# A change to a kernel

A Trainium2 kernel in Tile for eight cores. Each change is traced through the code before it is run; then its result is given, and at the end why.

## The inputs

From the reference program:

~~~python
D_MODEL = 1024
BATCH = 1
SEQ = 512
DEPTH = 1
HEAD_DIM = 64
H_FOX = 8
H_DSA = 8
W_FOX = H_FOX * HEAD_DIM
W_DSA = H_DSA * HEAD_DIM
MIX_WIDTH = W_FOX + W_DSA
H_IDX = 8
D_IDX = 64
TOPK_MAX = 256
Q_BLOCK = 128
EPS = 1e-6
IN_WIDTHS = (
    W_FOX, W_FOX, W_FOX,
    H_FOX,
    W_FOX,
    W_DSA, W_DSA, W_DSA,
    H_IDX * D_IDX,
    D_IDX,
    H_IDX,
    W_DSA,
)
N_IN = sum(IN_WIDTHS)
IN_SPLITS = tuple(int(v) for v in np.cumsum(IN_WIDTHS)[:-1])
kernel_name = "hybrid_fox_dsa_adaln_block"
_drawn_inputs = setup_float32
def setup_float32(seed: int = 0) -> dict:
    key = jax.random.key(0)
    ks = jax.random.split(key, 10)
    f32 = jnp.float32
    x = jax.random.normal(ks[0], (BATCH, SEQ, D_MODEL), f32)
    c = jax.random.normal(ks[1], (BATCH, D_MODEL), f32)
    w_mod = jax.random.normal(ks[2], (DEPTH, D_MODEL, 3 * D_MODEL), f32) * (0.5 * D_MODEL ** -0.5)
    b_mod = jax.random.normal(ks[3], (DEPTH, 3 * D_MODEL), f32) * 0.02
    norm_gain = 1.0 + 0.05 * jax.random.normal(ks[4], (DEPTH, D_MODEL), f32)
    w_in = jax.random.normal(ks[5], (DEPTH, D_MODEL, N_IN), f32) * (D_MODEL ** -0.5)
    b_forget = jax.random.normal(ks[6], (DEPTH, H_FOX), f32) * 0.1
    w_out = jax.random.normal(ks[7], (DEPTH, MIX_WIDTH, D_MODEL), f32) * (MIX_WIDTH ** -0.5)
    final_gain = 1.0 + 0.05 * jax.random.normal(ks[8], (D_MODEL,), f32)
    return {"x": x, "c": c, "w_mod": w_mod, "b_mod": b_mod, "norm_gain": norm_gain,
            "w_in": w_in, "b_forget": b_forget, "w_out": w_out, "final_gain": final_gain}
def setup_float32(seed=0):
    import zlib
    import numpy as np
    out = dict(_drawn_inputs(seed))
    spreads = {}
    factors = {'b_mod': 3.366, 'norm_gain': 2.771, 'b_forget': 8.0}
    for name, (base, spread) in spreads.items():
        noise = np.random.default_rng([zlib.crc32(name.encode()), seed]).standard_normal(out[name].shape)
        drawn = base * np.exp(spread * noise) if base else spread * noise
        out[name] = __import__('jax').numpy.asarray(drawn.astype(out[name].dtype))
    for name, factor in factors.items():
        out[name] = (out[name] * factor).astype(out[name].dtype)
    return out
def setup_inputs():
    return {k: jnp.asarray(v).astype(jnp.bfloat16) for k, v in setup_float32(0).items()}
~~~

## The kernel

This version passes the check below.

~~~python
from contextlib import ExitStack
import numpy as np
import ml_dtypes
import concourse.bass as bass
from concourse import mybir
from concourse.libnrt import PhysicalAddress, get_dma_mask_from_physical, logical_to_physical_core_id
from concourse.masks import make_identity
bf = mybir.dt.bfloat16
f32 = mybir.dt.float32
AF = mybir.ActivationFunctionType
OP = mybir.AluOpType
AX = mybir.AxisListType
EIGHT = ("core_a", "core_b", "hbm")
GROUPS = [list(range(8))]
NEG = -1.0e30
FLOOR = -1.0e29
def input_shard_spec():
    return {
        "x": (None, EIGHT, None),
        "w_mod": (None, None, EIGHT),
        "w_out": (None, EIGHT, None),
    }
O_QA, O_KA, O_VA, O_F, O_GA = 0, 512, 1024, 1536, 1544
O_QB, O_KB, O_VB, O_QI, O_KI, O_WI, O_GB = 2056, 2568, 3080, 3592, 4104, 4168, 4176
def _tables():
    p = np.arange(128)
    sel = np.zeros((128, 2, 4, 8, 16), np.float32)
    for lane in p:
        r = lane % 64
        sel[lane, lane // 64, r // 16, :, r % 16] = 1.0
    r = p % 64
    s = 256 * (p // 64)[:, None] + np.arange(256)[None, :]
    mk = np.zeros((128, 8, 256), np.float32)
    for c in range(8):
        t = 128 * (r // 16) + 16 * c + (r % 16)
        mk[:, c] = np.where(s > t[:, None], NEG, 0.0) + -1e-20 * s
    slope = 2.0 ** (-(np.arange(8) + 1.0))
    al = np.zeros((2, 1040 + 4096), np.float32)
    for h in range(8):
        for b in range(4):
            c = 16 + (h * 4 + b) * 32
            al[:, c : c + 16] = 2.0 ** (-(h + 1.0))
    k = np.arange(512)
    al[0, 1040:] = np.tile(256 * (k // 256), 8)
    al[1, 1040:] = np.tile(k % 256, 8)
    return (
        sel.reshape(128, 1024).astype(ml_dtypes.bfloat16),
        mk.reshape(128, 2048),
        al.astype(ml_dtypes.bfloat16),
    )
WARM0, WARM1, WARM2, WARM3, WARM4, WARM5, WARM6 = 5, 2, 4, 3, 0, 2, 6
def kernel(tc, ins, outs):
    nc = tc.nc
    sel_np, mk_np, al_np = _tables()
    d_sel = nc.inline_tensor(sel_np, "t_sel")
    d_mk = nc.inline_tensor(mk_np, "t_mk")
    d_al = nc.inline_tensor(al_np, "t_al")
    out = outs[0][0]
    with tc.tile_pool(name="sb", bufs=1) as sb, tc.tile_pool(
        name="ps", bufs=1, space=bass.MemoryType.PSUM
    ) as ps, tc.manual_schedule(), ExitStack() as stack:
        def psum(name, tag="mm", bufs=2, dtype=f32):
            return ps.tile([128, 512], dtype, tag=tag, bufs=bufs, name=name)
        def crit(name):
            return psum(name, "c", 1)
        def big(name):
            return psum(name, "big", 4)
        def sbt(shape, dtype, name, **kw):
            return sb.tile(list(shape), dtype, name=name, **kw)
        NSEM = 15
        used = iter(range(NSEM))
        def send(dst, src, pat, kind, stream, **kw):
            recv = cc.sems[next(used)]
            inc = cc.remote_dma_broadcast_einops(dst, src, remote_sem=recv, **{kind: pat}, **kw)
            cc.wait_inc(recv, inc, acquire=[dst])
        def exchange(dst, src, stream):
            send(dst, src.rearrange("d (s r) -> d s r", s=8), "H d S r -> S d H r", "rearrange", stream)
        def by_owner(ap):
            return ap.rearrange("d (s b i) -> d b s i", s=8, b=4)
        def nat(ap):
            return ap.rearrange("d (b s i) -> d b s i", s=8, b=4)
        xT = [sbt([128, 8, 256], bf, "xT%d" % h) for h in range(2)]
        xN = sbt([128, 8, 512], bf, "xN")
        modA = sbt([128, 8, 3], f32, "modA")
        ivA = sbt([128, 8, 4], bf, "ivA")
        RfA = sbt([128, 8, 64], f32, "RfA")
        qio = sbt([128, 8, 64], f32, "qio")
        woA = sbt([128, 8, 1024], bf, "woA")
        vbA = sbt([128, 8, 256], bf, "vbA")
        kbA = sbt([66, 8, 512], bf, "kbA")
        qbo = sbt([64, 8, 64], bf, "qbo")
        sgbo = sbt([128, 8, 64], bf, "sgbo")
        yao = sbt([128, 8, 64], bf, "yao")
        oN = sbt([128, 2, 2, 4, 256], bf, "oN")
        shared = [t[:] for t in (*xT, xN, modA, ivA, RfA, qio, woA, vbA, kbA, qbo, sgbo, yao, oN)]
        cc = stack.enter_context(tc.collective(replica_groups=GROUPS, shared_outs=shared, sems=NSEM))
        wi = ins["w_in"][0].rearrange("(k p) n -> p k n", p=128)
        Wq = sbt([128, 8, 136], bf, "Wq")
        Wa = sbt([128, 8, 128], bf, "Wa")
        Wv = sbt([128, 8, 129], bf, "Wv")
        Wb = sbt([128, 8, 256], bf, "Wb")
        xo = sbt([128, 512], bf, "xo")
        stc = sbt([8, 128], bf, "stc")
        st = sbt([32, 128], bf, "st")
        wm = sbt([128, 8, 384], bf, "wm")
        wms = ins["w_mod"][0].rearrange("(k p) n -> p k n", p=128)
        nc.sync.dma_start(out=wm[:, 0:4, :], in_=wms[:, 0:4, :])
        nc.scalar.dma_start(out=stc[:], in_=ins["c"][0].rearrange("(k p) -> k p", p=128))
        nc.sync.dma_start(out=xo[:], in_=ins["x"][0].rearrange("t (f c) -> (t f) c", f=2))
        nc.sync.dma_start(out=wm[:, 4:8, :], in_=wms[:, 4:8, :])
        nc.scalar.dma_start(out=st[0:8, :], in_=ins["norm_gain"][0].rearrange("(k p) -> k p", p=128))
        nc.scalar.dma_start(out=st[8:32, :], in_=ins["b_mod"][0].rearrange("(k p) -> k p", p=128))
        pid = nc.sync.partition_id()
        def load_w(dst, off, n=64):
            nc.sync.dma_start(out=dst, in_=wi[:, :, bass.ds(pid * n + off, n)])
        nc.sync.dma_start(out=Wq[:, :, 64:128], in_=wi[:, :, O_KI : O_KI + 64])
        load_w(Wq[:, :, 0:64], O_QI)
        zz = sbt([128, 512], bf, "zz")
        nc.vector.memset(zz[:], 0.0)
        dum = sbt([1, 4], f32, "dum")
        nc.scalar.activation(dum[:, 0:1], zz[0:1, 0:1], AF.Tanh)
        ident = sbt([128, 128], bf, "ident")
        make_identity(nc, ident[:])
        pidp = nc.gpsimd.partition_id()
        eps = sbt([128, 1], f32, "eps")
        nc.gpsimd.memset(eps[:], 1e-6)
        expo = sbt([128, 2], f32, "expo")
        nc.gpsimd.memset(expo[:, 0:1], -0.5)
        nc.gpsimd.memset(expo[:, 1:2], 0.5)
        i2f = sbt([128, 64], f32, "i2f")
        nc.vector.tensor_tensor(i2f[:], ident[:, 0:64], ident[:, 64:128], OP.add)
        i4 = sbt([128, 32], f32, "i4")
        nc.vector.tensor_reduce(i4[:], ident[:].rearrange("k (c m) -> k m c", c=4), AX.X, OP.add)
        pair = sbt([128, 4, 32], f32, "pair")
        nc.vector.tensor_copy(pair[:], i4[:].unsqueeze(1).broadcast_to([128, 4, 32]))
        c1 = sbt([4, 1], f32, "c1")
        nc.vector.tensor_copy(c1[:], ident[0:4, 2:3])
        c0 = sbt([4, 1], f32, "c0")
        nc.vector.tensor_scalar(c0[:], c1[:], -1.0, 1.0, OP.mult, OP.add)
        tm0 = sbt([128, 512], bf, "tm0")
        nc.gpsimd.memset(tm0[:], 1.0)
        nc.gpsimd.affine_select(
            tm0[:, 0:128], tm0[:, 0:128], pattern=[[1, 128]], compare_op=OP.is_ge, fill=0.0, base=0, channel_multiplier=-1
        )
        causal = sbt([128, 128], bf, "causal")
        nc.gpsimd.memset(causal[:], 0.0)
        nc.gpsimd.affine_select(
            causal[:], causal[:], pattern=[[-1, 128]], compare_op=OP.is_ge, fill=NEG, base=0, channel_multiplier=1
        )
        i2d = sbt([128, 128], f32, "i2d")
        tok = sbt([128, 2, 64], f32, "tok")
        nc.vector.tensor_copy(tok[:, 0, :], ident[:, 0::2])
        nc.vector.tensor_tensor(tok[:, 1, :], ident[:, 0::2], ident[:, 1::2], OP.add)
        nc.vector.tensor_copy(i2d[:].rearrange("k (t a) -> k t a", a=2), tok[:, 1, :].unsqueeze(2).broadcast_to([128, 64, 2]))
        swap = sbt([128, 2, 64], f32, "swap")
        nc.vector.tensor_copy(swap[:, 0, :], ident[:, 64:128])
        nc.vector.tensor_copy(swap[:, 1, :], ident[:, 0:64])
        qz = sbt([66, 16 + 1024], bf, "qz")
        po = [ps.tile([128, 512], f32, tag="o", bufs=1, name="po0")]
        def warm(n, t):
            for _ in range(n):
                nc.tensor.matmul(t[:], zz[:, 0:128], zz[:], start=True, stop=True)
        warm(WARM6, po[0])
        ptc = psum("ptc", dtype=bf)
        nc.tensor.transpose(ptc[:, 0:8], stc[:], ident[0:8, 0:8])
        cT = sbt([128, 8], f32, "cT")
        nc.vector.tensor_copy(cT[:], ptc[:, 0:8])
        th = sbt([128, 8], f32, "th")
        nc.scalar.activation(th[:], cT[:], AF.Tanh, scale=0.5)
        caf = sbt([128, 8], f32, "caf")
        nc.vector.scalar_tensor_tensor(caf[:], th[:], 1.0, cT[:], OP.add, OP.mult)
        ca = sbt([128, 8, 2], bf, "ca")
        nc.vector.tensor_copy(ca[:, :, 0], caf[:])
        nc.vector.tensor_tensor(ca[:, :, 1], caf[:], ca[:, :, 0], OP.subtract)
        pm = psum("pmod")
        def mod_part(k0):
            for k in range(k0, k0 + 4):
                for j in range(3):
                    nc.tensor.matmul(
                        pm[:, 2 * j : 2 * j + 2], wm[:, k, 128 * j : 128 * j + 128], ca[:, k, :],
                        start=k == 0 and j == 0, stop=k == 7 and j == 2,
                    )
        ptr = psum("ptr", dtype=bf)
        for j in range(4):
            nc.tensor.transpose(ptr[:, 128 * j : 128 * j + 128], xo[:, 128 * j : 128 * j + 128], ident[:])
        xto = sbt([128, 8, 64], bf, "xto")
        ptrv = ptr[:].rearrange("p (j t h) -> p h j t", j=4, h=2)
        sq = sbt([128, 512], bf, "sq")
        ssq = sbt([128, 1], f32, "ssq")
        nc.scalar.activation(sq[:], xo[:], AF.Square, accum_out=ssq[:])
        nc.vector.tensor_copy(xto[:, 0:4, :], ptrv[:, 0])
        nc.scalar.copy(xto[:, 4:8, :], ptrv[:, 1])
        warm(1, po[0])
        mod_part(0)
        mod_part(4)
        pss = crit("pss")
        nc.tensor.matmul(pss[:, 0:1], i2d[:], ssq[:], start=True, stop=True)
        mod = sbt([128, 3], f32, "mod")
        nc.vector.tensor_reduce(mod[:], pm[:, 0:6].rearrange("p (j l) -> p j l", l=2), AX.X, OP.add)
        send(modA[:], mod[:], "R p f -> S p R f", "repeat", "m")
        for h in range(2):
            send(xT[h][:], xto[:, 4 * h : 4 * h + 4, :].rearrange("p k t -> p (k t)"), "R p f -> S p R f", "repeat", "x")
        ms = sbt([128, 1], f32, "ms")
        nc.vector.tensor_scalar(ms[:], pss[:, 0:1], 1.0 / 1024, 1e-6, OP.mult, OP.add)
        warm(WARM1, po[0])
        pst = ps.tile([128, 512], bf, tag="big", bufs=4, name="pst")
        nc.tensor.transpose(pst[:, 0:32], st[:], ident[0:32, 0:32])
        stT = sbt([128, 32], f32, "stT")
        nc.vector.tensor_copy(stT[:], pst[:, 0:32])
        opb = sbt([128, 8], f32, "opb")
        nc.vector.tensor_scalar(opb[:], stT[:, 16:24], 1.0, None, OP.add)
        st2 = sbt([128, 2], f32, "st2")
        nc.gpsimd.tensor_tensor(st2[:], ms[:].broadcast_to([128, 2]), expo[:], OP.pow)
        warm(WARM0, po[0])
        Rf = RfA[:].rearrange("p r t -> p (r t)")
        mk = sbt([128, 256], f32, "mk")
        selt = sbt([128, 1024], bf, "selt")
        wo = sbt([128, 1024], bf, "wo")
        fg = sbt([128, 256], bf, "fg")
        bfg = sbt([128, 1], bf, "bfg")
        modc = sbt([128, 24], f32, "modc")
        nc.vector.tensor_scalar(modc[:].rearrange("p (r j) -> p r j", j=3), modA[:], 0.5, None, OP.mult)
        am = sbt([128, 8], f32, "am")
        nc.vector.tensor_tensor(am[:], modc[:, 8:16], opb[:], OP.add)
        nc.vector.tensor_tensor(am[:], am[:], stT[:, 0:8], OP.mult)
        sh = sbt([128, 8], f32, "sh")
        nc.vector.tensor_tensor(sh[:], modc[:, 0:8], stT[:, 8:16], OP.add)
        shl = sbt([128, 8, 4], bf, "shl")
        nc.vector.tensor_copy(shl[:, :, 0:3], sh[:].unsqueeze(2).broadcast_to([128, 8, 3]))
        xn = sbt([128, 512], bf, "xn")
        nc.vector.tensor_scalar(xn[:], xo[:], st2[:, 0:1], None, OP.mult)
        nc.vector.tensor_tensor(shl[:, :, 3], sh[:], shl[:, :, 0], OP.subtract)
        pso = big("pso")
        nc.tensor.matmul(pso[:, 0:64], st2[:, 0:1].broadcast_to([128, 128]), tok[:, 0, :], start=True, stop=True)
        pbi = psum("pbi")
        for kk in range(8):
            nc.tensor.matmul(pbi[0:4, 0:128], shl[:, kk, :], Wq[:, kk, 0:128], start=kk == 0, stop=kk == 7)
        WH = sbt([128, 8, 136], bf, "WH")
        WL = sbt([128, 8, 136], bf, "WL")
        inv4 = sbt([4, 512], bf, "inv4")
        b4 = sbt([4, 136], bf, "b4")
        xR = sbt([128, 8, 512], bf, "xR")
        xTo = sbt([128, 8, 2, 64], bf, "xTo")
        p1 = crit("p1")
        def xk(k):
            return xT[k // 4][:, :, 64 * (k % 4) : 64 * (k % 4) + 64]
        def heads(ap):
            return ap.rearrange("p (r t) -> p r t", r=8)
        def modulate(k, eng):
            src, dst = xN[:, :, 64 * k : 64 * k + 64], heads(xR[:, k, :])
            if eng is nc.scalar:
                eng.activation(dst, src, AF.Identity, scale=am[:, k : k + 1], bias=sh[:, k : k + 1])
            else:
                eng.tensor_scalar(dst, src, am[:, k : k + 1], sh[:, k : k + 1], OP.mult, OP.add)
        bh = sbt([4, 136], bf, "bh")
        bd = sbt([4, 136], f32, "bd")
        bh0 = sbt([4, 136], f32, "bh0")
        def fold(t, c, d):
            nc.vector.tensor_copy(bh[:, c:d], t[0:4, c:d])
            nc.vector.tensor_scalar(bh0[:, c:d], bh[:, c:d], c0[:], None, OP.mult)
            nc.vector.tensor_tensor(bd[:, c:d], t[0:4, c:d], bh[:, c:d], OP.subtract)
            nc.vector.scalar_tensor_tensor(b4[:, c:d], bd[:, c:d], c1[:], bh0[:, c:d], OP.mult, OP.add)
        for k in range(8):
            nc.scalar.activation(WH[:, k, 0:128], Wq[:, k, 0:128], AF.Copy, scale=am[:, k : k + 1])
            nc.vector.scalar_tensor_tensor(
                WL[:, k, 0:128], Wq[:, k, 0:128], am[:, k : k + 1], WH[:, k, 0:128], OP.mult, OP.subtract
            )
            if k == 1:
                sto = sbt([128, 64], f32, "sto")
                nc.vector.tensor_copy(sto[:], pso[:, 0:64])
                ivo = sbt([128, 4], bf, "ivo")
                nc.vector.tensor_copy(ivo[:], st2[:, 1:2].broadcast_to([128, 4]))
                gb16 = sbt([128, 8], bf, "gb16")
                nc.vector.tensor_tensor(ivo[:, 1:2], st2[:, 1:2], ivo[:, 0:1], OP.subtract)
                nc.vector.tensor_tensor(gb16[:], modc[:, 16:24], stT[:, 24:32], OP.add)
                nc.vector.tensor_copy(Wq[0:1, 0, 128:129], sto[0:1, 0:1])
                nc.sync.dma_start(out=Wq[:, :, 128:136], in_=wi[:, :, O_WI : O_WI + 8])
                send(RfA[:], sto[:], "R p t -> S p R t", "repeat", "st")
                send(ivA[:], ivo[:], "R p f -> S p R f", "repeat", "iv")
            if k == 2:
                xnto = sbt([128, 8, 64], bf, "xnto")
                ptnv = ptn[:].rearrange("p (j t h) -> p h j t", j=4, h=2)
                nc.vector.tensor_copy(xnto[:, 0:4, :], ptnv[:, 0])
            if k == 6:
                nc.scalar.copy(xnto[:, 4:8, :], ptnv[:, 1])
                nc.gpsimd.tensor_copy(xTo[:, :, 1, :], xTo[:, :, 0, :])
                send(xN[:], xnto[:].rearrange("p k t -> p (k t)"), "R p f -> S p R f", "repeat", "xn")
            nc.tensor.matmul(p1[:], WH[:, k, 0:128], xk(k), start=k == 0, stop=False)
            nc.tensor.matmul(p1[:], WL[:, k, 0:128], xk(k), start=False, stop=False)
            if k == 0:
                ptn = psum("ptn", dtype=bf)
                for j in range(4):
                    nc.tensor.transpose(ptn[:, 128 * j : 128 * j + 128], xn[:, 128 * j : 128 * j + 128], ident[:])
                for h in range(2):
                    xTf = xT[h][:].rearrange("p r f -> p (r f)").rearrange("p (b e k q i) -> p e q b k i", b=4, e=2, k=4, q=4)
                    nc.gpsimd.tensor_copy(
                        xTo[:, 4 * h : 4 * h + 4, 0, :].rearrange("p k (b i) -> p b k i", i=16),
                        xTf[:, bass.ds(pidp // 4, 1), bass.ds(pidp % 4, 1)].rearrange("p e q b k i -> p (e q b) k i"),
                    )
            if k == 5:
                pinv = psum("pinv")
                for r in range(8):
                    nc.tensor.matmul(
                        pinv[0:4, 64 * r : 64 * r + 64], ivA[:, r, :], ident[:, 0::2], start=True, stop=True
                    )
        nc.scalar.copy(inv4[:], pinv[0:4, :])
        fold(pbi, 0, 128)
        nc.tensor.matmul(p1[:], b4[:, 0:128], inv4[:], start=False, stop=True)
        pbw = psum("pbw")
        for kk in range(8):
            nc.tensor.matmul(pbw[0:4, 128:136], shl[:, kk, :], Wq[:, kk, 128:136], start=kk == 0, stop=kk == 7)
        aw = sbt([128, 8, 8], f32, "aw")
        nc.vector.tensor_tensor(aw[:], Wq[:, :, 128:136], am[:].unsqueeze(2).broadcast_to([128, 8, 8]), OP.mult)
        nc.vector.tensor_copy(WH[:, :, 128:136], aw[:])
        nc.vector.tensor_tensor(WL[:, :, 128:136], aw[:], WH[:, :, 128:136], OP.subtract)
        invo = sbt([4, 2, 64], bf, "invo")
        for a in range(2):
            nc.gpsimd.tensor_copy(
                invo[:, a].rearrange("o (b i) -> o b i", i=16),
                inv4[:].rearrange("o (b s i) -> o s b i", s=8, i=16)[:, bass.ds(pidp, 1)].rearrange("o s b i -> o (s b) i"),
            )
        qi = sbt([64, 512], f32, "qi")
        nc.scalar.copy(by_owner(qi[:]), nat(p1[0:64, :]))
        exchange(qio[64:128], qi[:], "qi")
        nc.scalar.copy(mk[0:1, 0:1], qi[0:1, 0:1])
        ki = sbt([128, 512], f32, "ki")
        nc.vector.tensor_tensor(ki[64:128, :], p1[64:128, :], Rf[64:128, :], OP.mult)
        fold(pbw, 128, 136)
        nc.scalar.copy(ki[0:64, :], ki[64:128, :])
        gr = []
        for h in range(2):
            pg = crit("pg") if h else big("pg")
            for j in range(4):
                nc.tensor.matmul(
                    pg[:, 128 * j : 128 * j + 128], gb16[:, 4 * h + j : 4 * h + j + 1].broadcast_to([128, 128]), ident[:],
                    start=True, stop=True,
                )
            gr.append(sbt([128, 512], bf, "gr", bufs=2))
            nc.scalar.copy(gr[h][:], pg[:])
        pw = psum("pw")
        for k in range(8):
            lhs = xTo[:, k].rearrange("p a t -> p (a t)")
            nc.tensor.matmul(pw[:, 0:8], lhs, WH[:, k, 128:136], start=k == 0, stop=False)
            nc.tensor.matmul(pw[:, 0:8], lhs, WL[:, k, 128:136], start=False, stop=False)
        nc.tensor.matmul(pw[:, 0:8], invo[:].rearrange("o a t -> o (a t)"), b4[:, 128:136], start=False, stop=True)
        nc.vector.tensor_copy(qio[0:64, 0:4, :], qio[64:128, 0:4, :])
        wown = sbt([128, 4], f32, "wown")
        for e in range(2):
            nc.vector.tensor_copy(wown[64 * e : 64 * e + 64], pw[64 * e : 64 * e + 64, e:8:2])
        modulate(0, nc.gpsimd)
        modulate(2, nc.scalar)
        modulate(3, nc.vector)
        Wd = sbt([128, 4, 64], f32, "Wd")
        for p_ in (2, 0, 3, 1):
            nc.gpsimd.tensor_scalar(Wd[:, p_, :], i2f[:], wown[:, p_ : p_ + 1], None, OP.mult)
        nc.sync.dma_start(out=mk[:], in_=d_mk[:, bass.ds(pid * 256, 256)])
        load_w(Wv[:, :, 0:64], O_VA)
        load_w(Wv[:, :, 64:128], O_VB)
        load_w(Wv[:, :, 128:129], O_F, n=1)
        nc.sync.dma_start(out=bfg[:], in_=ins["b_forget"][:, bass.ds(pid, 1)].broadcast_to([128, 1]))
        load_w(Wa[:, :, 0:64], O_QA)
        load_w(Wa[:, :, 64:128], O_KA)
        nc.sync.dma_start(out=wo[:], in_=ins["w_out"][0])
        for i, o in enumerate([O_QB, O_KB, O_GA, O_GB]):
            load_w(Wb[:, :, 64 * i : 64 * i + 64], o)
        nc.sync.dma_start(out=selt[:], in_=d_sel[:, :])
        nc.sync.dma_start(out=qz[64:66, :], in_=d_al[:, 0:1040])
        nc.sync.dma_start(out=kbA[64:66].rearrange("e h t -> e (h t)"), in_=d_al[:, 1040:5136])
        for q in range(4):
            nc.sync.dma_start(
                out=fg[32 * q : 32 * q + 32, :],
                in_=ins["final_gain"][None, 256 * q : 256 * q + 256].broadcast_to([32, 256]),
            )
        modulate(1, nc.gpsimd)
        rel = sbt([128, 4, 512], f32, "rel")
        tiles = {}
        order = (2, 0, 3, 1)
        for p_ in order:
            t = tiles[p_] = big("sc")
            u = slice(64 * (p_ // 2), 64 * (p_ // 2) + 64)
            nc.tensor.matmul(
                t[:], qio[u, 2 * p_ : 2 * p_ + 2, :].rearrange("d h r -> d (h r)"), ki[u, :], start=True, stop=True
            )
        psc = crit("psc")
        for i, p_ in enumerate(order):
            if i % 2:
                nc.scalar.activation(rel[:, p_, :], tiles[p_][:], AF.Relu)
            else:
                nc.vector.tensor_scalar(rel[:, p_, :], tiles[p_][:], 0.0, None, OP.max)
            if i == 0:
                modulate(4, nc.vector)
                modulate(5, nc.vector)
            if i == 2:
                modulate(6, nc.vector)
                modulate(7, nc.vector)
            for f in range(2):
                nc.tensor.matmul(
                    psc[64 * f : 64 * f + 64, 0:256], Wd[:, p_, :], rel[:, p_, 256 * f : 256 * f + 256],
                    start=i == 0, stop=i == 3,
                )
        nc.vector.memset(qz[0:64], 0.0)
        woS = sbt([128, 1024], bf, "woS")
        for h in range(2):
            nc.gpsimd.tensor_tensor(woS[:, 512 * h : 512 * h + 512], gr[h][:], wo[:, 512 * h : 512 * h + 512], OP.mult)
        mb0 = sbt([128, 128], bf, "mb0")
        nc.vector.tensor_scalar(mb0[:], mk[:, 0:128], FLOOR, NEG, OP.is_lt, OP.mult)
        sc = sbt([128, 256], f32, "sc")
        nc.vector.tensor_tensor(sc[:], psc[:, 0:256], mk[:], OP.add)
        vals = sbt([128, 128], f32, "vals")
        wk = sbt([128, 256], f32, "wk")
        state = dict(cur=sc, i=0)
        def rounds(n, fill=()):
            fill = list(fill)
            for _ in range(n):
                i = state["i"]
                nc.vector.max(vals[:, 8 * i : 8 * i + 8], state["cur"][:])
                if fill:
                    fill.pop(0)()
                if i < 15:
                    nc.vector.match_replace(wk[:], vals[:, 8 * i : 8 * i + 8], state["cur"][:], 2 * NEG)
                    state["cur"] = wk
                    if fill:
                        fill.pop(0)()
                state["i"] = i + 1
            assert not fill
        def proj(w, name):
            t = psum(name)
            for k in range(8):
                nc.tensor.matmul(t[:], w[:, k, :], xR[:, k, :], start=k == 0, stop=k == 7)
            return t
        va = sbt([128, 4, 64], bf, "va")
        vb = sbt([128, 4, 64], bf, "vb")
        pv = [psum("pv") for _ in range(2)]
        for t4 in range(4):
            o = 129 * (t4 % 2)
            for k in range(8):
                nc.tensor.matmul(
                    pv[t4 // 2][:, o : o + 129], xR[:, k, 128 * t4 : 128 * t4 + 128], Wv[:, k, :],
                    start=k == 0, stop=k == 7,
                )
        z = sbt([128, 4], f32, "z")
        for h in range(2):
            pvh = pv[h][:, 0:258].rearrange("p (a d) -> p a d", a=2)
            nc.scalar.activation(
                z[:, 2 * h : 2 * h + 2], pvh[:, :, 128], AF.Identity, bias=bfg[:]
            )
            nc.scalar.copy(va[:, 2 * h : 2 * h + 2], pvh[:, :, 0:64])
            nc.scalar.copy(vb[:, 2 * h : 2 * h + 2], pvh[:, :, 64:128])
        az = sbt([128, 4], f32, "az")
        nc.scalar.activation(az[:], z[:], AF.Abs)
        nc.scalar.activation(az[:], az[:], AF.Exp, scale=-1.0)
        nc.scalar.activation(az[:], az[:], AF.Ln, bias=1.0)
        rz = sbt([128, 4], f32, "rz")
        nc.scalar.activation(rz[:], z[:], AF.Relu, scale=-1.0)
        nlf = sbt([128, 4], f32, "nlf")
        nc.gpsimd.tensor_tensor(nlf[:], az[:], rz[:], OP.add)
        nlb = sbt([128, 2, 4], bf, "nlb")
        nc.gpsimd.tensor_copy(nlb[:, 0, :], nlf[:])
        nc.gpsimd.tensor_tensor(nlb[:, 1, :], nlf[:], nlb[:, 0, :], OP.subtract)
        nc.scalar.activation(dum[:, 1:2], zz[0:1, 0:1], AF.Exp)
        send(vbA[:], vb[:].rearrange("p a d -> p (a d)"), "R p f -> S p R f", "repeat", "vb")
        p2 = proj(Wa, "p2")
        qa = sbt([64, 512], bf, "qa")
        ka = sbt([64, 512], bf, "ka")
        nc.scalar.copy(ka[:], p2[64:128, :])
        nc.scalar.mul(qa[:], p2[0:64, :], 0.125)
        p3 = proj(Wb[:, :, 0:128], "p3")
        qb = sbt([64, 512], bf, "qb")
        nc.scalar.mul(by_owner(qb[:]), nat(p3[0:64, :]), 0.125)
        exchange(qbo[:], qb[:], "qb")
        kb = sbt([128, 512], bf, "kb")
        nc.scalar.copy(kb[64:128], p3[64:128, :])
        send(kbA[0:64], kb[64:128], "R p f -> S p R f", "repeat", "kb")
        send(woA[:], woS[:], "R p f -> S p R f", "repeat", "wo")
        pcu = crit("pcu")
        for i in range(4):
            n = 512 - 128 * i
            for e in range(2):
                nc.tensor.matmul(
                    pcu[:, 128 * i : 512], nlb[:, e, i : i + 1].broadcast_to([128, 128]), tm0[:, 0:n],
                    start=i == 0 and e == 0, stop=i == 3 and e == 1,
                )
        bcu = sbt([128, 512], f32, "bcu")
        nc.scalar.copy(bcu[:], pcu[:])
        fs = []
        for b in range(4):
            n = 128 * (b + 1)
            t = big("fs")
            nc.tensor.matmul(t[:, 0:n], qa[:, 128 * b : 128 * b + 128], ka[:, 0:n], start=True, stop=False)
            nc.tensor.matmul(t[:, n - 128 : n], ident[:], causal[:], start=False, stop=True)
            fs.append(t)
        ptA = sbt([128, 4, 512], bf, "ptA")
        fx = {}
        def fox1(b):
            n = 128 * (b + 1)
            lg = sbt([128, 512], f32, "lg", bufs=4)
            nm = sbt([128, 1], f32, "nm", bufs=4)
            nc.vector.tensor_tensor_reduce(lg[:, 0:n], fs[b][:, 0:n], bcu[:, 0:n], 1.0, NEG, OP.add, OP.max, nm[:])
            nmn = sbt([128, 1], f32, "nmn", bufs=4)
            nc.scalar.mul(nmn[:], nm[:], -1.0)
            pb = sbt([128, 512], bf, "pb", bufs=4)
            rs = sbt([128, 1], f32, "rs", bufs=4)
            nc.scalar.activation(pb[:, 0:n], lg[:, 0:n], AF.Exp, bias=nmn[:], accum_out=rs[:])
            fx[b] = pb, rs
        def fox2(b):
            pb, rs = fx[b]
            rc = sbt([128, 1], f32, "rc", bufs=4)
            nc.vector.reciprocal(rc[:], rs[:])
            dg = sbt([128, 128], bf, "dg", bufs=4)
            if b < 2:
                nc.gpsimd.tensor_scalar(dg[:], ident[:], rc[:], None, OP.mult)
            else:
                nc.scalar.activation(dg[:], ident[:], AF.Copy, scale=rc[:])
            fx[b] = pb, dg
        def fox3(b):
            n = 128 * (b + 1)
            pb, dg = fx[b]
            pt = crit("pt") if b % 2 else psum("pt")
            for j in range(b + 1):
                nc.tensor.matmul(
                    pt[:, 128 * j : 128 * j + 128], pb[:, 128 * j : 128 * j + 128], dg[:], start=True, stop=True
                )
            nc.scalar.copy(ptA[:, 0 : b + 1, 128 * b : 128 * b + 128], pt[:, 0:n].rearrange("p (j q) -> p j q", q=128))
        nc.gpsimd.tensor_copy(
            qz[0:64, 16:1040].rearrange("d (hb i) -> d hb i", i=32)[:, :, 0:16],
            qbo[:].rearrange("d h (b i) -> d (h b) i", i=16),
        )
        rounds(8)
        rounds(1, [lambda: fox1(0), lambda: fox1(1)])
        rounds(1, [lambda: fox1(2), lambda: fox1(3)])
        p4 = psum("p4")
        def p4_part(k0):
            for k in range(k0, k0 + 4):
                nc.tensor.matmul(p4[:], Wb[:, k, 128:256], xR[:, k, :], start=k == 0, stop=k == 7)
        p4_part(0)
        dl, dx = [], {}
        ptB = sbt([128, 4, 8, 4, 16], bf, "ptB")
        def dsa_mask(b, m_):
            n = 128 * (b + 1)
            t = dl[b]
            s0, s1 = selt[:, 128 * b : 128 * b + 128], selt[:, 512 + 128 * b : 640 + 128 * b]
            m = min(n, 256)
            nc.tensor.matmul(t[:, 0:m], s0, m_[:, 0:m], start=False, stop=n <= 256)
            if n > 256:
                nc.tensor.matmul(t[:, 256:n], s1, m_[:, 0 : n - 256], start=False, stop=True)
        for b in range(4):
            n = 128 * (b + 1)
            t = big("dl")
            for e in range(2):
                for p_ in range(4):
                    h = 2 * p_ + e
                    q0 = 16 + (h * 4 + b) * 32 - 16 * e
                    nc.tensor.matmul(
                        t[32 * p_ : 32 * p_ + 32, 0:n], qz[:, q0 : q0 + 32], kbA[:, h, 0:n],
                        start=e == 0, stop=False, tile_position=(0, 32 * p_),
                    )
            dl.append(t)
            if b == 0:
                dsa_mask(0, mb0)
        p4_part(4)
        rounds(1, [lambda: fox2(0), lambda: fox2(1)])
        rounds(1, [lambda: fox2(2), lambda: fox2(3)])
        g2 = sbt([128, 512], f32, "g2")
        g1 = sbt([128, 512], f32, "g1")
        sg = sbt([128, 512], bf, "sg")
        for b in range(4):
            fox3(b)
            if b == 2:
                nc.scalar.activation(g1[:], g1[:], AF.Copy, bias=1.0)
            if b == 1:
                nc.scalar.mul(by_owner(g2[:]), nat(p4[:]), 0.5)
                nc.scalar.activation(by_owner(g1[:]), nat(p4[:]), AF.Tanh, scale=0.5)
        warm(WARM2, po[0])
        nc.gpsimd.tensor_tensor(sg[:], g1[:], g2[:], OP.mult)
        exchange(sgbo[0:64], sg[64:128], "gb")
        def dsa_exp(b):
            n = 128 * (b + 1)
            t = dl[b]
            nm = sbt([128, 1], f32, "nmB", bufs=4)
            nc.vector.tensor_reduce(nm[:], t[:, 0:n], AX.X, OP.max, negate=True)
            pb = sbt([128, 512], bf, "pbB", bufs=4)
            rs = sbt([128, 1], f32, "rsB", bufs=4)
            nc.scalar.activation(pb[:, 0:n], t[:, 0:n], AF.Exp, bias=nm[:], accum_out=rs[:])
            dx[b] = pb, rs
        def dsa_diag(b, eng=nc.vector):
            pb, rs = dx[b]
            rc = sbt([128, 1], f32, "rcB", bufs=4)
            nc.vector.reciprocal(rc[:], rs[:])
            dg = sbt([128, 128], bf, "dgB", bufs=4)
            if eng is nc.scalar:
                eng.activation(dg[:], ident[:], AF.Copy, scale=rc[:])
            else:
                eng.tensor_scalar(dg[:], ident[:], rc[:], None, OP.mult)
            dx[b] = pb, dg
        def dsa_t(b, j0=0, j1=None):
            pb, dg = dx[b]
            pt = big("ptb") if j0 else psum("ptb")
            for j in range(j0, j1 or b + 1):
                nc.tensor.matmul(
                    pt[:, 128 * j : 128 * j + 128], pb[:, 128 * j : 128 * j + 128], dg[:], start=True, stop=True
                )
            return pt
        def dsa_put(b, pt, j0, j1, act):
            dst = ptB[:, j0:j1, :, b, :]
            src = pt[:, 128 * j0 : 128 * j1].rearrange("p (j h i) -> p j h i", h=8, i=16)
            if act:
                nc.scalar.copy(dst, src)
            else:
                nc.vector.tensor_copy(dst, src)
        def out_proj(g, y, w0, last):
            for p_ in range(4):
                for h in range(4):
                    nc.tensor.matmul(
                        po[g][32 * h : 32 * h + 32, 0:256], y(p_), woA[:, w0 + p_, 256 * h : 256 * h + 256],
                        start=False, stop=last and p_ == 3, tile_position=(0, 32 * h),
                    )
        rounds(13 - state["i"])
        rounds(1, [lambda: dsa_exp(0)])
        rounds(1)
        swp = swap[:].rearrange("p a b -> p (a b)")
        psw, psx = psum("psw"), psum("psx")
        nc.tensor.matmul(psw[:, 8:128], swp, vals[:, 0:120][:, ::-1], start=True, stop=True)
        def residual(g):
            for k in range(2):
                for h in range(4):
                    nc.tensor.matmul(
                        po[g][32 * h : 32 * h + 32, 128 * k : 128 * k + 128],
                        xTo[:, 2 * h + k, 0, 32 * g : 32 * g + 32], ident[:],
                        start=k == 0, stop=False, tile_position=(0, 32 * h),
                    )
        residual(0)
        rounds(1)
        nc.tensor.matmul(psx[:, 0:8], swp, vals[:, 120:128][:, ::-1], start=True, stop=True)
        pya = crit("pya")
        for j in range(4):
            nc.tensor.matmul(
                pya[0:64, 128 * j : 512], va[:, j, :], ptA[:, j, 128 * j : 512], start=j == 0, stop=j == 3
            )
        mg = sbt([128, 128], f32, "mg")
        nc.vector.scalar_tensor_tensor(mg[:, 8:128], vals[:, 8:128], FLOOR, psw[:, 8:128], OP.max, OP.max)
        nc.vector.scalar_tensor_tensor(mg[:, 0:8], vals[:, 0:8], FLOOR, psx[:, 0:8], OP.max, OP.max)
        thr = sbt([128, 1], f32, "thr")
        nc.vector.tensor_reduce(thr[:], mg[:], AX.X, OP.min)
        dsa_diag(0, nc.scalar)
        mb = sbt([128, 256], bf, "mb")
        nc.vector.tensor_scalar(mb[:], sc[:], thr[:], NEG, OP.is_lt, OP.mult)
        ya = sbt([64, 512], bf, "ya")
        yc = sbt([64, 512], f32, "yc")
        nc.scalar.copy(by_owner(yc[:]), nat(pya[0:64, :]))
        nc.gpsimd.tensor_tensor(ya[:], yc[:], sg[0:64], OP.mult)
        exchange(yao[0:64], ya[:], "ya")
        nc.gpsimd.tensor_copy(sgbo[64:128, 0::2, :], sgbo[0:64, 1::2, :])
        nc.gpsimd.tensor_copy(yao[64:128, 0::2, :], yao[0:64, 1::2, :])
        for b in (1, 3, 2):
            dsa_mask(b, mb)
        pt0 = dsa_t(0)
        po.append(crit("po1"))
        residual(1)
        warm(WARM3, psum("pwm"))
        def attend(g):
            py = big("py")
            for p_ in range(4):
                for e in range(2):
                    h = 2 * p_ + e
                    nj = 2 * g + 2
                    for j in range(nj):
                        b0 = max(j, 2 * g)
                        nc.tensor.matmul(
                            py[64 * e : 64 * e + 64, 32 * p_ + 16 * (b0 - 2 * g) : 32 * p_ + 32],
                            vbA[:, h, 64 * j : 64 * j + 64],
                            ptB[:, j, h, b0 : 2 * g + 2, :].rearrange("p b i -> p (b i)"),
                            start=j == 0, stop=j == nj - 1,
                        )
            yb = sbt([128, 4, 32], bf, "yb", bufs=2)
            nc.vector.tensor_tensor(
                yb[:], py[:, 0:128].rearrange("p (a r) -> p a r", a=4), sgbo[:, 0::2, 32 * g : 32 * g + 32], OP.mult
            )
            return yb
        fin = {}
        def finish_a(g):
            sq2 = sbt([128, 256], bf, "sq2", bufs=2)
            ssq2 = sbt([128, 1], f32, "ssq2", bufs=2)
            nc.scalar.activation(sq2[:], po[g][:, 0:256], AF.Square, accum_out=ssq2[:])
            pss2 = psum("pss2")
            nc.tensor.matmul(pss2[:, 0:1], pair[:].rearrange("k a r -> k (a r)"), ssq2[:], start=True, stop=True)
            fin[g] = pss2
        def finish_b(g):
            rms = sbt([128, 1], f32, "rms", bufs=2)
            nc.scalar.activation(rms[:], fin[g][:, 0:1], AF.Sqrt, scale=1.0 / 1024, bias=eps[:])
            rstd2 = sbt([128, 1], f32, "rstd2", bufs=2)
            nc.vector.reciprocal(rstd2[:], rms[:])
            on = sbt([128, 256], bf, "on", bufs=2)
            nc.vector.scalar_tensor_tensor(on[:], po[g][:, 0:256], rstd2[:], fg[:], OP.mult, OP.mult)
            fin[g] = on
        osem = {g: cc.sems[next(used)] for g in (0, 1)}
        def to_rank0(g):
            engines = [mybir.EngineType.Pool]
            if g:
                engines.append(mybir.EngineType.SP)
            for arm in tc.SwitchCoreId(engines):
                rank = arm.logical % 8
                phys = [logical_to_physical_core_id(arm.logical - rank + r, arm.node_id_4) for r in range(8)]
                to = PhysicalAddress.from_phys(phys[0], node_id=arm.node_id_4)
                mask = [get_dma_mask_from_physical(p, phys[0]) for p in phys]
                pieces = []
                for h in range(4):
                    for b in range(2):
                        p = 32 * h + 16 * b
                        dst = bass.Dst(oN[16 * rank : 16 * rank + 16, g, b, h, :], rid=to.rid, pnc=to.pnc, write_sem=osem[g].sem)
                        pieces.append(([fin[g][p : p + 16, :]], [dst]))
                cc.remote_dma_fused([bass.RemoteDMATransfer(dma_engine_mask=mask[rank], pieces=pieces)])
                if rank == 0 and g:
                    for w in range(2):
                        cc.wait_inc(osem[w], sum(m.bit_count() for m in mask), acquire=[oN[:, w]])
                        for b in range(2):
                            r0 = 256 * w + 128 * b
                            nc.sync.dma_start(out=out[r0 : r0 + 128, :], in_=oN[:, w, b].rearrange("p h f -> p (h f)"))
        dsa_exp(1)
        dsa_put(0, pt0, 0, 1, True)
        dsa_exp(3)
        dsa_exp(2)
        dsa_diag(1)
        dsa_diag(3)
        pt1 = dsa_t(1)
        warm(WARM4, big("pwm"))
        dsa_put(1, pt1, 0, 2, True)
        pt3 = dsa_t(3, 0, 2), dsa_t(3, 2, 4)
        dsa_diag(2)
        dsa_put(3, pt3[0], 0, 2, True)
        nc.scalar.activation(dum[:, 2:3], zz[0:1, 0:1], AF.Sqrt)
        dsa_put(3, pt3[1], 2, 4, False)
        pt2 = dsa_t(2)
        out_proj(0, lambda p_: yao[:, 2 * p_, 0:32], 0, False)
        dsa_put(2, pt2, 0, 3, False)
        yb0 = attend(0)
        out_proj(1, lambda p_: yao[:, 2 * p_, 32:64], 0, False)
        out_proj(0, lambda p_: yb0[:, p_, :], 4, True)
        yb1 = attend(1)
        finish_a(0)
        out_proj(1, lambda p_: yb1[:, p_, :], 4, True)
        finish_b(0)
        to_rank0(0)
        finish_a(1)
        finish_b(1)
        to_rank0(1)
~~~

## The check

Each version is built for the chip and then run in the instruction-level simulator with its race detector on. The run must end, and the outputs must be finite and agree with the reference within bounds. A version can fail by a data race, a semaphore race, a deadlock, NaN or inf, wrong values, a read of memory that it has not written, or a refusal by the build. The simulator fills memory that was never written with NaN and refuses most reads of bytes that still belong to an earlier tile. Tile gives a tile its slot at its first write; tiles of one tag take their slots in the order in which the code first writes them, while other ready work may be reordered; a deadlock over slots is found when the kernel is built. The race detector takes semaphore waits and drains, with what follows from them, as order. Queue order serves between TensorE's matmuls and transposes, except in the row-tile case below; on another engine it does not order a compute instruction's write after an earlier compute instruction's read, whatever the distance. It also counts as data races, when nothing orders them, two engines on one PSUM bank and 32-partition quadrant, reads included; two matmuls from different row tiles of one tiling mode into one bank and quadrant; and two Pool instructions in which different Q7 cores both read or both write the same 16 partitions, the cores being counted from each operand's start partition. A wait on an engine's compute instruction covers its earlier compute instructions. Most reads of SBUF or PSUM bytes last written under another tensor's name are refused, padding included.

## Change 1, to the kernel above

~~~diff
--- before.py
+++ after.py
@@ -82,7 +82,7 @@
         xT = [sbt([128, 8, 256], bf, "xT%d" % h) for h in range(2)]
         xN = sbt([128, 8, 512], bf, "xN")
         modA = sbt([128, 8, 3], f32, "modA")
-        ivA = sbt([128, 8, 4], bf, "ivA")
+        ivA = sbt([4, 8, 64], bf, "ivA")
         RfA = sbt([128, 8, 64], f32, "RfA")
         qio = sbt([128, 8, 64], f32, "qio")
         woA = sbt([128, 8, 1024], bf, "woA")
@@ -237,7 +237,7 @@
             nc.tensor.matmul(pbi[0:4, 0:128], shl[:, kk, :], Wq[:, kk, 0:128], start=kk == 0, stop=kk == 7)
         WH = sbt([128, 8, 136], bf, "WH")
         WL = sbt([128, 8, 136], bf, "WL")
-        inv4 = sbt([4, 512], bf, "inv4")
+        inv4 = ivA[:].rearrange("o r t -> o (r t)")
         b4 = sbt([4, 136], bf, "b4")
         xR = sbt([128, 8, 512], bf, "xR")
         xTo = sbt([128, 8, 2, 64], bf, "xTo")
@@ -276,8 +276,12 @@
                 nc.vector.tensor_copy(Wq[0:1, 0, 128:129], sto[0:1, 0:1])
                 nc.sync.dma_start(out=Wq[:, :, 128:136], in_=wi[:, :, O_WI : O_WI + 8])
                 send(RfA[:], sto[:], "R p t -> S p R t", "repeat", "st")
-                send(ivA[:], ivo[:], "R p f -> S p R f", "repeat", "iv")
             if k == 2:
+                pio = psum("pio")
+                nc.tensor.matmul(pio[0:4, 0:64], ivo[:], ident[:, 0::2], start=True, stop=True)
+                ivt = sbt([4, 64], bf, "ivt")
+                nc.vector.tensor_copy(ivt[:], pio[0:4, 0:64])
+                send(ivA[:], ivt[:], "R o t -> S o R t", "repeat", "iv")
                 xnto = sbt([128, 8, 64], bf, "xnto")
                 ptnv = ptn[:].rearrange("p (j t h) -> p h j t", j=4, h=2)
                 nc.vector.tensor_copy(xnto[:, 0:4, :], ptnv[:, 0])
@@ -297,15 +301,8 @@
                         xTo[:, 4 * h : 4 * h + 4, 0, :].rearrange("p k (b i) -> p b k i", i=16),
                         xTf[:, bass.ds(pidp // 4, 1), bass.ds(pidp % 4, 1)].rearrange("p e q b k i -> p (e q b) k i"),
                     )
-            if k == 5:
-                pinv = psum("pinv")
-                for r in range(8):
-                    nc.tensor.matmul(
-                        pinv[0:4, 64 * r : 64 * r + 64], ivA[:, r, :], ident[:, 0::2], start=True, stop=True
-                    )
-        nc.scalar.copy(inv4[:], pinv[0:4, :])
         fold(pbi, 0, 128)
-        nc.tensor.matmul(p1[:], b4[:, 0:128], inv4[:], start=False, stop=True)
+        nc.tensor.matmul(p1[:], b4[:, 0:128], inv4, start=False, stop=True)
         pbw = psum("pbw")
         for kk in range(8):
             nc.tensor.matmul(pbw[0:4, 128:136], shl[:, kk, :], Wq[:, kk, 128:136], start=kk == 0, stop=kk == 7)
@@ -317,7 +314,7 @@
         for a in range(2):
             nc.gpsimd.tensor_copy(
                 invo[:, a].rearrange("o (b i) -> o b i", i=16),
-                inv4[:].rearrange("o (b s i) -> o s b i", s=8, i=16)[:, bass.ds(pidp, 1)].rearrange("o s b i -> o (s b) i"),
+                inv4.rearrange("o (b s i) -> o s b i", s=8, i=16)[:, bass.ds(pidp, 1)].rearrange("o s b i -> o (s b) i"),
             )
         qi = sbt([64, 512], f32, "qi")
         nc.scalar.copy(by_owner(qi[:]), nat(p1[0:64, :]))
@@ -730,13 +727,13 @@
         nc.scalar.activation(dum[:, 2:3], zz[0:1, 0:1], AF.Sqrt)
         dsa_put(3, pt3[1], 2, 4, False)
         pt2 = dsa_t(2)
-        out_proj(0, lambda p_: yao[:, 2 * p_, 0:32], 0, False)
         dsa_put(2, pt2, 0, 3, False)
         yb0 = attend(0)
-        out_proj(1, lambda p_: yao[:, 2 * p_, 32:64], 0, False)
+        out_proj(0, lambda p_: yao[:, 2 * p_, 0:32], 0, False)
         out_proj(0, lambda p_: yb0[:, p_, :], 4, True)
         yb1 = attend(1)
         finish_a(0)
+        out_proj(1, lambda p_: yao[:, 2 * p_, 32:64], 0, False)
         out_proj(1, lambda p_: yb1[:, p_, :], 4, True)
         finish_b(0)
         to_rank0(0)
~~~

### Trace

1. The hunks, in order.
   - `ivA` goes from [128, 8, 4] to [4, 8, 64] bf16 and is still in `shared`.
   - `inv4` stops being a tile and becomes a [4, 512] view of `ivA`.
   - The send of `ivo` at k == 1 goes. At k == 2 come `pio` (PSUM tag "mm", bufs 2), a PE matmul, a VectorE copy into `ivt` [4, 64], and a send of `ivt`.
   - `pinv` (tag "mm", k == 5) and the ScalarE copy into `inv4` go.
   - The last `p1` matmul and the `invo` copies read the view.
   - Near the end, `out_proj(0, yao)` moves after `attend(0)`, and `out_proj(1, yao)` after `finish_a(0)`.

2. Values. Formerly `pinv[0:4, 64*r + t]` was the sum over p of `ivA[p, r, c] * ident[p, 2t]`, which is rank r's `ivo[2t, c]`. Now `pio[c, t] = ivo[2t, c]` on the owner. `ivt` rounds it to bf16, and `ivo` is already bf16, so nothing is lost. "R o t -> S o R t" places rank r's block at `ivA[:, r, :]`. Flattening gives column 64*r + t, the same layout as before. No wrong value arises here.

3. Operand legality. `ivo[:]` is [128, 4] stationary and `ident[:, 0::2]` is [128, 64] moving, both bf16 with 128 contraction rows. The output is [4, 64] fp32 at partition 0, in one bank. VectorE reads that PSUM tile and writes SBUF. The final `p1` matmul contracts 4 rows, with `b4[:, 0:128]` against `inv4` [4, 512], both starting at partition 0. This is legal.

4. Who writes the moved bytes first? `ivo` is completed at k == 1 by `nc.vector.tensor_tensor(ivo[:, 1:2], ...)`, ahead of the k == 2 matmul. `ivA` is filled by the send, whose `cc.wait_inc(recv, inc, acquire=[dst])` covers all of `ivA[:]`. The `p1` matmul and the Pool copies into `invo` read it under that name. The iv send still draws its semaphore after "st" and before "xn", so `next(used)` gives every stream the same number as before. No unwritten read shows.

5. Can `pio` get a slot? The "mm" tiles in order of first write are `ptc`, `ptr` (its transposes precede `mod_part(0)`), `pm`, `pbi`, `ptn`, then `pio`. With two slots, `pbi` and `ptn` follow the release of earlier tiles:
   - `ptc` is read by the `cT` copy.
   - `ptr` is read by the two `xto` copies.
   - `pm` is read by the reduction into `mod`.
   
   All of those readers come before the loop. Just before `pio`, then, the two live tiles are `pbi` and `ptn`.
   - `pbi` is last read in `fold(pbi, 0, 128)` on VectorE, after the loop.
   - `ptn` is read by `nc.vector.tensor_copy(xnto[:, 0:4, :], ptnv[:, 0])` at k == 2 and by `nc.scalar.copy(xnto[:, 4:8, :], ptnv[:, 1])` at k == 6.
   
   Neither is free when `pio` is first written, so the matmul waits for one of those sets of readers.

6. Did the passing code meet the same shortage? There `pinv` was the third tile, first written at k == 5, and it needed `ptn` released. Its readers were the VectorE copy at k == 2, already issued, and the ScalarE copy at k == 6. ScalarE reached that copy through the `WH` activations, which read only `Wq` and `am`. The only consumer of `pinv`, `nc.scalar.copy(inv4[:], pinv[0:4, :])`, came after it on ScalarE. PE stalled, ScalarE ran ahead, and the slot came free. So waiting on a release later in the text is tolerable only if the releasing engine is not itself held by the waiting tile.

7. The same test for `pio`, by engine queue.
   - VectorE after `WL` at k == 2: `nc.vector.tensor_copy(ivt[:], pio[0:4, 0:64])`, then `nc.vector.tensor_copy(xnto[:, 0:4, :], ptnv[:, 0])`, then `WL` for k = 3..7, then `fold(pbi, 0, 128)`.
   - PE: the `pio` matmul, then the `p1` pair for k = 2.
   - - ScalarE: `WH` for k = 3..6, then the second `ptn` copy.
   
   The `ivt` copy needs the `pio` matmul. That matmul needs the slot of `ptn` or `pbi`. Release of `ptn` needs the `xnto[:, 0:4]` copy, which stands directly behind the `ivt` copy on VectorE. Release of `pbi` needs `fold`, still further behind on VectorE. Both routes close a cycle through the one VectorE queue, and ScalarE running ahead does not help.

8. Could reordering open it? The `xnto[:, 0:4]` copy is ready once `xn` has been transposed, so a scheduler free to lift it over the `ivt` copy would let `ptn` go after the k == 6 ScalarE copy. The pools, however, are opened with `tc.manual_schedule()`, and the text interleaves fillers such as `warm` by hand, which suggests that each engine keeps its written order. Its builder lines are not printed, so some doubt remains. With written order kept, the cycle does not depend on timing or data.

9. First trips: k = 0 issues `WH`, `WL`, two `p1` matmuls and the `ptn` transposes. k = 1 issues `sto`, `ivo`, `gb16` and the "st" send. k = 2 stops at `pio`. A middle trip (k = 5) and the last (k = 7) add no "mm" tile now. After the loop `pbw` and `pw` would have found slots released by `fold` and the `pio` reader, but PE does not get there.

10. The moved `out_proj` calls. `residual(0)` and `residual(1)` open the banks with start at k == 0, and all `out_proj` calls use `start=False`. For g = 0 the yao part still precedes the yb0 part, which has `last` True. For g = 1 the yao part precedes the yb1 part. Neither call takes a new PSUM tile. `finish_a(0)` reads `po[0]`, in tag "o", while `out_proj(1, ...)` writes `po[1]`, in tag "c", so the banks differ. The added PE wait for the `pss2` matmul is on ScalarE's square of `po[0]`, which needs nothing from `out_proj(1, ...)`. The `yb1` multiply reads `py` and `sgbo` only. No cycle and no bank conflict arises here.

11. Weighing: the value layout, operand rules, semaphore numbering and the tail reorder all close. The PSUM slot cycle of steps 5 to 8 does not: three overlapping "mm" tiles share two slots, and both candidate releases sit behind the consumer of the third on VectorE. The forecast is a deadlock over slots, found at build. The remaining chance of a pass rests on the scheduler moving the `xnto` copy ahead of the `ivt` copy.

Verdict before the run: it deadlocks (chance of passing: 14 in 100).

### Result

The version deadlocked.

~~~text
concourse.bass_interp.DeadlockException: Deadlock detected!
Tile pio_327 (needed by I-328, InstMatmult from kernel.py::281) is waiting for a slot of tag 'mm' of pool 'ps' (bufs=2); all of that tag's slots are held by pbi_281, ptn_303.
If the tiles on a line above must be live at the same time, raise bufs= for their tag or give some of them another tag.
Core 0, ins I-330, InstTensorCopy from kernel.py::283 deadlocked waiting for instruction I-328, InstMatmult from kernel.py::281 to complete in instruction I-330
Core 0, ins I-331, InstRemoteDMABroadcastHostgenTriggerAnt from kernel.py::74 deadlocked waiting for instruction I-330, InstTensorCopy from kernel.py::283 to complete in instruction I-331
Core 0, ins I-332, InstRemoteWaitInc from kernel.py::75 deadlocked waiting for instruction I-331, InstRemoteDMABroadcastHostgenTriggerAnt from kernel.py::74 to complete in instruction I-332
Core 0, ins I-334, InstTensorCopy from kernel.py::287 deadlocked waiting for instruction I-330, InstTensorCopy from kernel.py::283 to start in instruction I-334
Core 0, ins I-335, InstMatmult from kernel.py::292 deadlocked waiting for instruction I-328, InstMatmult from kernel.py::281 to start in instruction I-335
Core 0, ins I-336, InstMatmult from kernel.py::293 deadlocked waiting for instruction I-335, InstMatmult from kernel.py::292 to start in instruction I-336
Core 0, ins I-338, InstTensorScalarPtr from kernel.py::265 deadlocked waiting for instruction I-334, InstTensorCopy from kernel.py::287 to start in instruction I-338
Core 0, ins I-339, InstMatmult from kernel.py::292 deadlocked waiting for instruction I-336, InstMatmult from kernel.py::293 to start in instruction I-339
Core 0, ins I-340, InstMatmult from kernel.py::293 deadlocked waiting for instruction I-338, InstTensorScalarPtr from kernel.py::265 to complete in instruction I-340
Core 0, ins I-340, InstMatmult from kernel.py::293 de
~~~

## Trying a fix

Steps 5 to 7 found this: pio_327 (I-328) wants an "mm" slot held by pbi_281 and ptn_303, while the xnto copy I-334 queues behind the ivt copy I-330. A repair needs a slot outside "mm"; "big" has four and only pst and pso so far.

~~~diff
--- before.py
+++ after.py
@@ -278,5 +278,5 @@
                 send(RfA[:], sto[:], "R p t -> S p R t", "repeat", "st")
             if k == 2:
-                pio = psum("pio")
+                pio = big("pio")
                 nc.tensor.matmul(pio[0:4, 0:64], ivo[:], ident[:, 0::2], start=True, stop=True)
                 ivt = sbt([4, 64], bf, "ivt")
~~~

The `pio` matmul no longer depends on `ptn` or `pbi`, so the `ivt` and `xnto` copies can run in written order. PSUM stays at 2 + 1 + 4 + 1 = 8 banks. `pg` takes the next "big" slot, and the score tiles need only releases whose readers come earlier. `pbw` and `pw` follow `fold` and the `ptn` copies. The remaining risk is the four-partition broadcast into `ivA` and the moved tail calls, which the deadlock hid. Chance of passing: 84 in 100.

The patched version passed the check.

The run confirms that moving `pio` to "big" clears the deadlock and that the four-partition send and the tail order pass with it, though no run tested those hunks alone; the patched version was not run on a chip. The patch cures the fault and keeps every part of the change. It gives up one unused "big" slot, so the first score tile now needs an earlier tile's release. The printed code shows no second place to mend. A slot outside "mm" was not strictly needed, contrary to what was said before the run: by the printed code, with the `ivt` copy written after the VectorE copy into `xnto[:, 0:4, :]`, neither reader of `ptn` would stand behind the reader of `pio`, as with `pinv`. That order was not run.

## Why change 1 failed

The deciding rule comes from the code and the message: a tile cannot get a slot if every possible release stands behind that tile's own reader on one engine kept in written order.

In the starting kernel `pinv` was protected by its place. It was first written at k == 5, after the VectorE read of `ptn`, and its own reader on ScalarE came after the other read of `ptn`.

On a chip. The build stops while the instructions are being ordered, so no program exists and nothing reaches a chip.

The trace in hindsight. Step 7 decided it: it followed both possible releases back to the VectorE queue. Step 5's count of live tiles and step 6's account of why `pinv` was harmless also hold.

Step 8 rested on a guess about `tc.manual_schedule()`, whose builder lines are not printed. The result settles it for this queue: I-334 waits for I-330 to start, so written order was kept on VectorE. The layout, operand, semaphore and tail-order checks in steps 2, 3, 4 and 10 agree with the pass of the patched version, which keeps all those edits.

To carry over. When a new PSUM tile is inserted under a full tag in a manually scheduled kernel, list the live tiles and their remaining reads and writes, and check that for at least one of them no remaining read or write stands behind the new tile's own write or reader on the same engine, or itself waits for, or stands behind any other instruction that waits for, the new tile's write or work queued after it.
